# A change to a kernel

A Trainium2 kernel in Tile for eight cores. Each change is traced through the code before it is run; then its result is given, and at the end why.

## The inputs

From the reference program:

~~~python
D_MODEL = 1024
BATCH = 1
SEQ = 512
DEPTH = 1
CONV_C = 1024
CONV_W = 31
FOX_HEADS = 16
FOX_HD = 64
FOX_W = FOX_HEADS * FOX_HD
Q_BLOCK = 128
IN_SPLITS = (CONV_C, CONV_C, FOX_W, FOX_W, FOX_W, FOX_HEADS, D_MODEL, D_MODEL)
IN_COLS = sum(IN_SPLITS)
PEER_HEADS = 8
PEER_NKEYS = 128
PEER_EXPERTS = PEER_NKEYS * PEER_NKEYS
PEER_DK = 256
PEER_TOPK = 16
PEER_CHUNK = 128
EPS = 1e-6
NEG = -1e30
kernel_name = "hybrid_conv_fox_peer_block"
_drawn_inputs = setup_float32
def setup_float32(seed: int = 0) -> dict:
    key = jax.random.key(0)
    ks = jax.random.split(key, 20)
    f32 = jnp.float32
    D = D_MODEL
    nrm = lambda k, shape, s: jax.random.normal(k, shape, f32) * s
    return {
        "x": nrm(ks[0], (BATCH, SEQ, D), 1.0),
        "norm1_g": 1.0 + nrm(ks[1], (D,), 0.02),
        "w_in": nrm(ks[2], (D, IN_COLS), D ** -0.5),
        "conv_w": nrm(ks[3], (CONV_W, CONV_C), CONV_W ** -0.5),
        "conv_b": nrm(ks[4], (CONV_C,), 0.02),
        "conv_ln_g": 1.0 + nrm(ks[5], (CONV_C,), 0.02),
        "conv_ln_b": nrm(ks[6], (CONV_C,), 0.02),
        "w_conv_out": nrm(ks[7], (CONV_C, D), CONV_C ** -0.5),
        "fox_bf": 1.0 + 4.0 * jax.random.uniform(ks[8], (FOX_HEADS,), f32),
        "w_fox_out": nrm(ks[9], (FOX_W, D), FOX_W ** -0.5),
        "w_out": nrm(ks[10], (D, D), D ** -0.5),
        "norm2_g": 1.0 + nrm(ks[11], (D,), 0.02),
        "peer_wq": nrm(ks[12], (D, PEER_HEADS * PEER_DK), D ** -0.5),
        "peer_k1": nrm(ks[13], (PEER_HEADS, PEER_NKEYS, PEER_DK // 2), (PEER_DK // 2) ** -0.5),
        "peer_k2": nrm(ks[14], (PEER_HEADS, PEER_NKEYS, PEER_DK // 2), (PEER_DK // 2) ** -0.5),
        "peer_u": nrm(ks[15], (PEER_EXPERTS, D), D ** -0.5),
        "peer_v": nrm(ks[16], (PEER_EXPERTS, D), PEER_HEADS ** -0.5),
        "normf_g": 1.0 + nrm(ks[17], (D,), 0.02),
    }
def setup_float32(seed=0):
    import zlib
    import numpy as np
    out = dict(_drawn_inputs(seed))
    spreads = {}
    factors = {'norm1_g': 2.818,
     'conv_ln_g': 11.544,
     'conv_ln_b': 12.207,
     'normf_g': 8.245,
     'conv_b': 5.343,
     'norm2_g': 4.913}
    for name, (base, spread) in spreads.items():
        noise = np.random.default_rng([zlib.crc32(name.encode()), seed]).standard_normal(out[name].shape)
        drawn = base * np.exp(spread * noise) if base else spread * noise
        out[name] = __import__('jax').numpy.asarray(drawn.astype(out[name].dtype))
    for name, factor in factors.items():
        out[name] = (out[name] * factor).astype(out[name].dtype)
    return out
def setup_inputs():
    return {k: jnp.asarray(v).astype(jnp.bfloat16) for k, v in setup_float32(0).items()}
~~~

## The kernel

This version passes the check below.

~~~python
from contextlib import ExitStack
import concourse.bass as bass
import concourse.tile as tile
from concourse import mybir
ALL = ("core_a", "core_b", "hbm")
BF = mybir.dt.bfloat16
F32 = mybir.dt.float32
U32 = mybir.dt.uint32
AF = mybir.ActivationFunctionType
OP = mybir.AluOpType
AX = mybir.AxisListType
def input_shard_spec():
    return {
        "conv_w": (None, ALL),
        "conv_b": (ALL,),
        "fox_bf": (ALL,),
        "peer_wq": (None, ALL),
        "peer_k1": (ALL, None, None),
        "peer_k2": (ALL, None, None),
        "peer_u": (ALL, None),
        "peer_v": (ALL, None),
    }
def bc(ap, shape):
    return ap.to_broadcast(shape)
def kernel(tc, ins, outs):
    nc = tc.nc
    with nc.allow_low_precision(reason="bf16 matmul operands"), ExitStack() as es:
        E = mybir.EngineType
        es.enter_context(tc.manual_schedule(engines={E.PE, E.Activation, E.DVE, E.SP}))
        _body(tc, nc, ins, outs[0], es)
def _body(tc, nc, ins, out, es):
    D, T, P = 1024, 512, 128
    EPS = 1e-6
    x = ins["x"].rearrange("b s d -> (b s) d")
    w_in = ins["w_in"]
    group = [list(range(8))]
    keep = es.enter_context(tc.sbuf_pool(name="keep", bufs=1))
    snd_g = keep.tile([P, 8, 64], BF, name="snd_g")
    rcv_g = keep.tile([P, 8, 64], BF, name="rcv_g")
    snd_m = keep.tile([P, 8, 64], BF, name="snd_m")
    rcv_m = keep.tile([P, 8, 64], BF, name="rcv_m")
    snd_c = keep.tile([P, 8, 64], BF, name="snd_c")
    rcv_c = keep.tile([P, 8, 64], BF, name="rcv_c")
    snd_o = keep.tile([P, T], BF, name="snd_o")
    rcv_o = keep.tile([P, 8, T], BF, name="rcv_o")
    h2T = [keep.tile([P, 4, 64], BF, name=f"h2T{h}") for h in range(2)]
    h2all = [keep.tile([P, 8, 4, 64], BF, name=f"h2all{h}") for h in range(2)]
    scr = keep.tile([1, 8, 8], BF, name="scr")
    col = es.enter_context(ExitStack())
    ctx = {}
    ctx["cc"] = col.enter_context(tc.collective(
        replica_groups=group, shared_outs=[rcv_c[:], rcv_g[:], rcv_m[:], rcv_o[:], h2all[0][:], h2all[1][:]], sems=6))
    sem = list(ctx["cc"].sems)
    def send(k, dst, src, **pat):
        inc = ctx["cc"].remote_dma_broadcast_einops(dst[:], src, remote_sem=sem[k], **pat)
        return lambda: ctx["cc"].wait_inc(sem[k], inc, acquire=[dst[:]])
    late = es.enter_context(tc.sbuf_pool(name="late", bufs=1, side="right"))
    prestk = es.enter_context(ExitStack())
    pre = prestk.enter_context(tc.sbuf_pool(name="pre", bufs=1, side="right"))
    mid = es.enter_context(ExitStack())
    mp = mid.enter_context(tc.sbuf_pool(name="mid", bufs=1))
    early = es.enter_context(ExitStack())
    ep = early.enter_context(tc.sbuf_pool(name="early", bufs=1, side="right"))
    nc.scalar.preload_act_table_set("natural_log_exp_and_others")
    xt = [ep.tile([P, D], BF, name=f"xt{i}") for i in range(4)]
    for i in range(4):
        nc.sync.dma_start(out=xt[i][:], in_=x[i * P:(i + 1) * P, :])
    ident = keep.tile([P, P], BF, name="ident")
    nc.gpsimd.memset(ident[:], 0.0)
    nc.gpsimd.affine_select(out=ident[:], in_=ident[:], pattern=[[-1, P]], compare_op=OP.not_equal,
                            fill=1.0, base=0, channel_multiplier=1)
    g1row = keep.tile([8, P], BF, name="g1row")
    nc.scalar.dma_start(out=g1row[:], in_=ins["norm1_g"].rearrange("(k p) -> k p", p=P))
    def wcol(t, off, n, k0=0, k1=8):
        nc.sync.dma_start(out=t, in_=w_in[k0 * P:k1 * P, bass.ds(pid * n + off, n)].rearrange("(k p) c -> p k c", p=P))
    pid = nc.sync.partition_id()
    wt = {}
    def wproj(nm, off, ks=((0, 8),)):
        wt[nm] = ep.tile([P, 8, P], BF, name="w_" + nm)
        for k0, k1 in ks:
            wcol(wt[nm][:, k0:k1], off, P, k0, k1)
    halves = ((0, 4), (4, 8))
    wproj("q", 2048, halves)
    w_v = ep.tile([P, 8, 130], BF, name="w_v")
    wcol(w_v[:, :, 128:130], 5120, 2)
    for k0, k1 in halves:
        wcol(w_v[:, k0:k1, 0:128], 4096, P, k0, k1)
    wproj("k", 3072, halves)
    wproj("ag", 1024)
    wproj("av", 0)
    wproj("ga", 5136)
    wproj("gb", 6160)
    x_own = keep.tile([64, D], BF, name="x_own")
    nc.sync.dma_start(out=x_own[:], in_=x[bass.ds(pid * 64, 64), :])
    wco = mp.tile([P, 8, D], BF, name="wco")
    wfo = mp.tile([P, 8, P], BF, name="wfo")
    wo = mp.tile([P, 8, D], BF, name="wo")
    def big(t, nm, k0=0, k1=8):
        for k in range(k0, k1):
            nc.sync.dma_start(out=t[:, k, :], in_=ins[nm][k * P:(k + 1) * P, :])
    nc.sync.dma_start(out=wfo[:], in_=ins["w_fox_out"][:, bass.ds(pid * P, P)].rearrange("(k p) c -> p k c", p=P))
    big(wco, "w_conv_out")
    wq = keep.tile([P, 8, 256], BF, name="wq")
    kn = keep.tile([P, 2, P], BF, name="kn")
    gf = keep.tile([P, P], BF, name="gf")
    DEPS = D * EPS
    deps = keep.tile([P, 1], F32, name="deps")
    nc.vector.memset(deps[:], DEPS)
    cwrow = keep.tile([32, P], BF, name="cwrow")
    nc.gpsimd.dma_start(out=cwrow[0:31, :], in_=ins["conv_w"][:, :])
    nc.gpsimd.dma_start(out=cwrow[31:32, :], in_=ins["conv_b"][:].unsqueeze(0))
    bfb = keep.tile([P, 2], BF, name="bfb")
    nc.gpsimd.dma_start(out=bfb[:], in_=ins["fox_bf"][:].unsqueeze(0).to_broadcast([P, 2]))
    crow = keep.tile([24, P], BF, name="crow")
    for i, nm in enumerate(["norm2_g", "conv_ln_g", "conv_ln_b"]):
        nc.gpsimd.dma_start(out=crow[i * 8:i * 8 + 8, :], in_=ins[nm].rearrange("(k p) -> k p", p=P))
    warm = keep.tile([P, 512], BF, name="warm")
    nc.vector.memset(warm[:], 0.0)
    ones = keep.tile([P, P], BF, name="ones")
    nc.vector.memset(ones[:], 1.0)
    tri = keep.tile([P, 2, P], BF, name="tri")
    nc.gpsimd.memset(tri[:], -1.0)
    nc.gpsimd.affine_select(out=tri[:, 0, :], in_=tri[:, 0, :], pattern=[[1, P]], compare_op=OP.is_ge,
                            fill=0.0, base=0, channel_multiplier=-1)
    cmask = keep.tile([P, P], BF, name="cmask")
    nc.gpsimd.memset(cmask[:], 0.0)
    nc.gpsimd.affine_select(out=cmask[:], in_=cmask[:], pattern=[[-1, P]], compare_op=OP.is_ge,
                            fill=-1e30, base=0, channel_multiplier=1)
    iou = keep.tile([P, P], U32, name="iou")
    nc.gpsimd.iota(iou[:], pattern=[[1, P]], base=0, channel_multiplier=0)
    iota2 = keep.tile([P, P, 2], BF, name="iota2")
    nc.gpsimd.tensor_copy(iota2[:], bc(iou[:].unsqueeze(2), [P, P, 2]))
    M7, M14 = 0xFFFFFF80, 0xFFFFC000
    cst = keep.tile([P, 2], U32, name="cst")
    nc.vector.memset(cst[:, 0:1], M7)
    nc.vector.memset(cst[:, 1:2], M14)
    c3 = ep.tile([P, 4, 38], BF, name="c3")
    nc.gpsimd.memset(c3[:], 0.0)
    selb = keep.tile([38, 2, P], BF, name="selb")
    sela = keep.tile([38, 2], BF, name="sela")
    ps = es.enter_context(tc.psum_pool(name="ps", bufs=1))
    def acc(shape=(P, 512), dt=F32, tag="acc", bufs=4):
        return ps.tile(list(shape), dt, tag=tag, bufs=bufs, name="ps_" + tag)
    def trp(shape, dt=BF):
        return ps.tile(list(shape), dt, tag="tr", bufs=2, name="ps_tr")
    pw = acc()
    for _ in range(5):
        nc.tensor.matmul(pw[:], warm[:, 0:P], warm[:], start=True, stop=True)
    g1s = keep.tile([P, 8], F32, name="g1s")
    g1p = trp([P, 8])
    nc.tensor.transpose(g1p[:], g1row[:], ident[0:8, 0:8])
    nc.vector.tensor_scalar(g1s[:], g1p[:], 32.0, None, OP.mult)
    hT = ep.tile([P, 8, T], BF, name="hT")
    for i in range(4):
        pxa, pxb = trp([P, 5, P]), acc((P, 3, P), BF)
        for k in range(8):
            nc.tensor.transpose(pxa[:, k, :] if k < 5 else pxb[:, k - 5, :], xt[i][:, k * P:(k + 1) * P], ident[:])
        ts = slice(i * P, (i + 1) * P)
        nc.vector.tensor_tensor(hT[:, 0:5, ts], pxa[:], bc(g1s[:, 0:5].unsqueeze(2), [P, 5, P]), OP.mult)
        for k in range(5, 8):
            nc.scalar.activation(hT[:, k, ts], pxb[:, k - 5, :], AF.Copy, scale=g1s[:, k:k + 1])
    rt = ep.tile([P, 4], F32, name="rt")
    for i in range(4):
        sq = ep.tile([P, D], BF, name="sqx", tag="tmp2", bufs=2)
        if i % 2 == 0:
            nc.vector.scalar_tensor_tensor(sq[:], xt[i][:], 1.0, xt[i][:], OP.mult, OP.mult, accum_out=rt[:, i:i + 1])
        else:
            nc.scalar.activation(sq[:], xt[i][:], AF.Square, accum_out=rt[:, i:i + 1])
    for o in (0, 32):
        r = slice(o, o + 6)
        nc.gpsimd.tensor_add(sela[r], ident[r, o:o + 2], ident[r, o + 2:o + 4])
        nc.gpsimd.tensor_add(sela[r], sela[r], ident[r, o + 4:o + 6])
        nc.gpsimd.tensor_copy(selb[r], bc(sela[r].unsqueeze(2), [6, 2, P]))
    nc.scalar.activation(rt[:], rt[:], AF.Ln, bias=deps[:])
    nc.scalar.activation(rt[:], rt[:], AF.Exp, scale=-0.5)
    def proj(w, p_=None, c=slice(0, T), ks=(0, 8)):
        p_ = p_ or acc()
        for k in range(*ks):
            nc.tensor.matmul(p_[:, c], w[:, k, :], hT[:, k, c], start=(k == 0), stop=(k == 7))
        return p_
    qT = ep.tile([P, T], BF, name="qT")
    kT = ep.tile([P, T], BF, name="kT")
    pq = acc()
    for c0, c1, k0, k1 in ((0, 256, 0, 4), (256, 384, 0, 4), (0, 384, 4, 8), (384, 512, 0, 8)):
        for k in range(k0, k1):
            nc.tensor.matmul(pq[:, c0:c1], wt["q"][:, k, :], hT[:, k, c0:c1], start=(k == 0 and c0 == 0),
                             stop=(k == 7 and c1 == 512))
    vv = ep.tile([P, 4, P], BF, name="vv")
    fz = ep.tile([P, 4, 2], F32, name="fz")
    pvs = [acc((P, 2, 130)), acc((P, 2, 130))]
    for k0, k1 in halves:
        for t in range(4):
            for k in range(k0, k1):
                nc.tensor.matmul(pvs[t // 2][:, t % 2, :], hT[:, k, t * P:(t + 1) * P], w_v[:, k, :],
                                 start=(k + t % 2 == 0), stop=(k == 7 and t % 2 == 1))
    cps = trp([P, 32])
    nc.tensor.transpose(cps[:], cwrow[:], ident[0:32, 0:32])
    for t in range(4):
        nc.vector.scalar_tensor_tensor(fz[:, t, :], pvs[t // 2][:, t % 2, 128:130], rt[:, t:t + 1], bfb[:], OP.mult, OP.add)
    fn = ep.tile([P, 4, 2], F32, name="fn")
    nc.vector.scalar_tensor_tensor(fn[:], fz[:], -1.0, fz[:], OP.mult, OP.min)
    rh = ep.tile([P, 2, 4], F32, name="rh")
    rhb = ep.tile([P, 4], BF, name="rhb")
    nc.vector.tensor_copy(rhb[:], rt[:])
    nc.vector.tensor_tensor(rh[:, 1], rt[:], rhb[:], OP.subtract)
    dgr = ep.tile([P, 2, 4, P], BF, name="dgr")
    for i in range(4):
        nc.vector.tensor_scalar(dgr[:, 0, i], ident[:], rt[:, i:i + 1], None, OP.mult)
        nc.gpsimd.tensor_scalar(dgr[:, 1, i], ident[:], rh[:, 1, i:i + 1], 1.0, OP.mult, OP.mult)
    NV, NA = 5, 5
    NP = NV + NA
    cw = keep.tile([P, 31], F32, name="cw")
    cb = keep.tile([P, 1], F32, name="cb")
    dg = ep.tile([P, 31 - NP, P], BF, name="dg")
    def vcopy(t):
        nc.scalar.activation(vv[:, t, :], pvs[t // 2][:, t % 2, 0:128], AF.Copy, scale=rt[:, t:t + 1])
    vcopy(0)
    nc.scalar.activation(fn[:], fn[:], AF.Exp)
    nc.scalar.activation(fn[:], fn[:], AF.Ln, bias=1.0)
    vcopy(1)
    vcopy(2)
    vcopy(3)
    nc.scalar.preload_act_table_set("exp_and_others")
    fl = ep.tile([P, 4, 2], F32, name="fl")
    nc.vector.scalar_tensor_tensor(fl[:], fz[:], 0.0, fn[:], OP.min, OP.subtract)
    def split3(dst, src):
        nc.vector.tensor_copy(dst[:, :, 0, :], src[:])
        nc.vector.tensor_tensor(src[:], src[:], dst[:, :, 0, :], OP.subtract)
        nc.vector.tensor_copy(dst[:, :, 1, :], src[:])
        nc.vector.tensor_tensor(dst[:, :, 2, :], src[:], dst[:, :, 1, :], OP.subtract)
    l3 = ep.tile([P, 4, 3, 2], BF, name="l3")
    split3(l3, fl)
    nc.vector.tensor_scalar(cw[:], cps[:, 0:31], 0.5, None, OP.mult)
    nc.vector.tensor_copy(cb[:], cps[:, 31:32])
    for k in range(31 - NP):
        nc.gpsimd.tensor_scalar(dg[:, k, :], ident[:], cw[:, NP + k:NP + k + 1], 1.0, OP.mult, OP.mult)
    pk = proj(wt["k"])
    prb = ps.tile([P, T], F32, tag="po", bufs=1, name="ps_o")
    for a in range(2):
        nc.tensor.matmul(prb[:], ones[:], dgr[:, a].rearrange("p i q -> p (i q)"), start=(a == 0), stop=(a == 1))
    rb = ep.tile([P, T], F32, name="rb")
    nc.scalar.copy(rb[:], prb[:])
    pcum = acc((P, 4, 6), tag="sm", bufs=1)
    for i in range(4):
        for a in range(i + 1):
            nc.tensor.matmul(pcum[:, i, :], tri[:, 0 if a == i else 1, :], l3[:, a].rearrange("p s h -> p (s h)"),
                             start=(a == 0), stop=(a == i))
    cs = ep.tile([P, 4, 2], F32, name="cs")
    nc.vector.reduce_sum(cs[:], pcum[:].rearrange("p i (s h) -> p i h s", h=2), AX.X)
    split3(c3[:, :, 0:6].rearrange("p i (s h) -> p i s h", h=2), cs)
    nc.vector.tensor_copy(c3[:, :, 32:38], c3[:, :, 0:6])
    nc.vector.scalar_tensor_tensor(qT[:], pq[:], 0.125, rb[:], OP.mult, OP.mult)
    nc.vector.tensor_tensor(kT[:], pk[:], rb[:], OP.mult)
    pag = proj(wt["ag"], trp([P, T], F32), ks=(0, 6))
    pn = trp([38, T])
    for i in range(4):
        nc.tensor.transpose(pn[:, i * P:(i + 1) * P], c3[:, i], ident[:])
    ncp = ep.tile([38, T], BF, name="ncp")
    nc.scalar.copy(ncp[:], pn[:])
    proj(wt["ag"], pag, ks=(6, 8))
    g2s = keep.tile([P, 8], F32, name="g2s")
    lgs = keep.tile([P, 8], F32, name="lgs")
    lbs = keep.tile([P, 8], F32, name="lbs")
    zc = ep.tile([P, T + 30], BF, name="zc")
    nc.gpsimd.memset(zc[:, 0:30], 0.0)
    tg = ep.tile([P, T], F32, name="tg", tag="tmp2", bufs=2)
    cacc = ep.tile([P, T], F32, name="cacc")
    pcvs = []
    def conv_v(k0, k1):
        for k in range(k0, k1):
            if k == 0:
                nc.vector.tensor_scalar(cacc[:], zc[:, 0:T], cw[:, 0:1], cb[:], OP.mult, OP.add)
            else:
                nc.vector.scalar_tensor_tensor(cacc[:], zc[:, k:k + T], cw[:, k:k + 1], cacc[:], OP.mult, OP.add)
    def conv_p(k0, k1):
        if k0 == 0:
            pcvs.append(acc(tag="sm", bufs=1))
        for k in range(k0, k1):
            nc.tensor.matmul(pcvs[0][:], dg[:, k, :], zc[:, NP + k:NP + k + T], start=(k == 0), stop=(k == 30 - NP))
    pacc = []
    def conv_a(n):
        for _ in range(n):
            k = NV + len(pacc)
            tp = ep.tile([P, T], F32, name="tp", bufs=3)
            nc.scalar.activation(tp[:], zc[:, k:k + T], AF.Copy, scale=cw[:, k:k + 1])
            if pacc:
                nc.gpsimd.tensor_tensor(tp[:], tp[:], pacc[-1][:], OP.add)
            pacc.append(tp)
    po = []
    prs = {}
    def att_m(p):
        qt = 3 - p
        N = (qt + 1) * P
        sps = [acc(), acc()]
        hh = [slice(0, 64), slice(64, 128)]
        for h in range(2):
            nc.tensor.matmul(sps[h][:, 0:N], qT[hh[h], qt * P:(qt + 1) * P], kT[hh[h], 0:N], start=True, stop=False)
        for h in range(2):
            nc.tensor.matmul(sps[h][:, 0:N], selb[h * 32:h * 32 + 6, h, :], ncp[h * 32:h * 32 + 6, 0:N], start=False, stop=False)
        for h in range(2):
            nc.tensor.matmul(sps[h][:, qt * P:N], ident[:], cmask[:], start=False, stop=True)
        prs[p] = (sps, None)
    def att_x(p):
        N = (4 - p) * P
        sps = prs[p][0]
        nm = ep.tile([P, 2], F32, name="nm", bufs=2)
        for h in range(2):
            nc.vector.tensor_reduce(nm[:, h:h + 1], sps[h][:, 0:N], AX.X, OP.max, negate=True)
        prs[p] = (sps, nm)
    def att_s(p):
        att_m(p)
        att_x(p)
    rss = {}
    def att_e(p):
        N = (4 - p) * P
        sps, nm = prs[p]
        rss[p] = ep.tile([P, 2], F32, name="rs", bufs=2)
        prs[p] = []
        for h in range(2):
            pr = ep.tile([P, T], BF, name="pr", bufs=4)
            nc.scalar.activation(pr[:, 0:N], sps[h][:, 0:N], AF.Exp, bias=nm[:, h:h + 1], accum_out=rss[p][:, h:h + 1])
            prs[p].append(pr)
    def att_n(p, hs=(0, 1)):
        N = (4 - p) * P
        for h in hs:
            nc.vector.reciprocal(rss[p][:, h:h + 1], rss[p][:, h:h + 1])
            nc.vector.tensor_scalar(prs[p][h][:, 0:N], prs[p][h][:, 0:N], rss[p][:, h:h + 1], None, OP.mult)
    pts_ = {}
    def att_t(p, hs=(0, 1)):
        qt = 3 - p
        N = (qt + 1) * P
        pts_.setdefault(p, [])
        for h in hs:
            pt = trp([P, T])
            for kt in range(qt + 1):
                nc.tensor.transpose(pt[:, kt * P:(kt + 1) * P], prs[p][h][:, kt * P:(kt + 1) * P], ident[:])
            pts = ep.tile([P, T], BF, name="pts", bufs=4)
            if h and p < 3:
                nc.vector.tensor_copy(pts[:, 0:N], pt[:, 0:N])
            else:
                nc.scalar.copy(pts[:, 0:N], pt[:, 0:N])
            pts_[p].append(pts)
    def att_v(p):
        qt = 3 - p
        if p == 0:
            po.append(ps.tile([P, T], F32, tag="po", bufs=1, name="ps_o"))
        for kt in range(qt + 1):
            for h in range(2):
                hs = slice(h * 64, h * 64 + 64)
                nc.tensor.matmul(po[0][hs, qt * P:(qt + 1) * P], vv[:, kt, hs], pts_[p][h][:, kt * P:(kt + 1) * P],
                                 start=(kt == 0), stop=(kt == qt))
    tgb = ep.tile([P, T], F32, name="tgb", tag="tmp2", bufs=2)
    def gate_out(dst, p_):
        nc.vector.tensor_tensor(dst, p_[:], rb[:], OP.mult)
    ln = {}
    def ln_a():
        mps = acc((P, 64), tag="sm", bufs=1)
        for k in range(8):
            nc.tensor.matmul(mps[:], ones[:], rcv_c[:, k, :], start=(k == 0), stop=(k == 7))
        mean = pre.tile([P, 64], F32, name="mean")
        nc.vector.tensor_scalar(mean[:], mps[:], 1.0 / D, None, OP.mult)
        xc = pre.tile([P, 8, 64], F32, name="xc", tag="f", bufs=2)
        nc.vector.tensor_tensor(xc[:], rcv_c[:], bc(mean[:].unsqueeze(1), [P, 8, 64]), OP.subtract)
        xq = pre.tile([P, 8, 64], BF, name="xq")
        nc.scalar.activation(xq[:], xc[:], AF.Square)
        xc2 = pre.tile([P, 8, 64], F32, name="xc2", tag="f", bufs=2)
        nc.gpsimd.tensor_tensor(xc2[:], xc[:], bc(lgs[:].unsqueeze(2), [P, 8, 64]), OP.mult)
        ln["xc"], ln["xq"] = xc2, xq
    def ln_b():
        vps = acc((P, 64), tag="sm", bufs=1)
        for k in range(8):
            nc.tensor.matmul(vps[:], ones[:], ln["xq"][:, k, :], start=(k == 0), stop=(k == 7))
        rstd = pre.tile([P, 64], F32, name="rstd")
        nc.scalar.activation(rstd[:], vps[:], AF.Ln, bias=deps[:])
        nc.scalar.activation(rstd[:], rstd[:], AF.Exp, scale=-0.5)
        ln["rstd"] = rstd
    def ln_c():
        xc, rstd = ln["xc"], ln["rstd"]
        nc.vector.tensor_tensor(xc[:], xc[:], bc(rstd[:].unsqueeze(1), [P, 8, 64]), OP.mult)
        for h in range(2):
            c = slice(4 * h, 4 * h + 4)
            nc.vector.tensor_tensor(xc[:, c], xc[:, c], bc(lbs[:, c].unsqueeze(2), [P, 4, 64]), OP.add)
    def ln_d():
        xc = ln["xc"]
        ex = pre.tile([P, 8, 64], F32, name="ex", tag="f", bufs=2)
        ln["yT"] = []
        for h in range(2):
            c = slice(4 * h, 4 * h + 4)
            nc.scalar.activation(ex[:, c], xc[:, c], AF.Tanh)
            yT = pre.tile([P, 4, 64], BF, name=f"yT{h}")
            nc.vector.scalar_tensor_tensor(yT[:], ex[:, c], 1.0, xc[:, c], OP.add, OP.mult)
            ln["yT"].append(yT)
    UT = [keep.tile([P, 8, P], BF, name=f"UT{j}") for j in range(16)]
    U3 = ins["peer_u"].rearrange("(j p) d -> p j d", p=P)
    def uload(j):
        nc.sync.dma_start(out=UT[j][:].rearrange("p k e -> p (k e)"), in_=U3[:, j, :])
    uts = {}
    def utr(j, bs=(0, 1)):
        uts.setdefault(j, [])
        for b in bs:
            if j % 2 == 0:
                pt = acc((P, 4, P), BF)
            elif b == 0:
                pt = trp([P, 4, P])
            else:
                pt = ps.tile([P, 4, P], BF, tag="po", bufs=1, name="ps_o")
            for k in range(4):
                nc.tensor.transpose(pt[:, k, :], UT[j][:, b * 4 + k, :], ident[:])
            uts[j].append(pt)
    def uev(j, engs=(0, 1)):
        for b in range(2):
            if engs[b] is None:
                continue
            if engs[b]:
                nc.scalar.copy(UT[j][:, 4 * b:4 * b + 4, :], uts[j][b][:])
            else:
                nc.vector.tensor_copy(UT[j][:, 4 * b:4 * b + 4, :], uts[j][b][:])
    def after(k, ap):
        nc.sync.dma_start(out=scr[0:1, k, :], in_=ap)
    s16 = keep.tile([P, 240], BF, name="s16")
    nc.gpsimd.memset(s16[:], 0.0)
    nc.gpsimd.tensor_copy(s16[:, 112:128], ident[:, 0:16])
    for r in range(1, 8):
        nc.gpsimd.tensor_add(s16[:, 112:128], s16[:, 112:128], ident[:, r * 16:(r + 1) * 16])
    quad = keep.tile([P, 8, 16], F32, name="quad")
    nc.gpsimd.tensor_copy(quad[:], bc(s16[:, 112:128].unsqueeze(1), [P, 8, 16]))
    quadb = keep.tile([P, 8, 16], BF, name="quadb")
    nc.gpsimd.tensor_copy(quadb[:], quad[:])
    nc.vector.tensor_tensor(tg[:], pag[:], rb[:], OP.mult)
    nc.scalar.activation(tg[:], tg[:], AF.Tanh, scale=0.5)
    att_s(0)
    pav = proj(wt["av"], ps.tile([P, T], F32, tag="po", bufs=1, name="ps_o"))
    att_e(0)
    nc.vector.scalar_tensor_tensor(tg[:], tg[:], 1.0, rb[:], OP.add, OP.mult)
    att_n(0, (0,))
    nc.vector.tensor_tensor(zc[:, 30:], tg[:], pav[:], OP.mult)
    att_n(0, (1,))
    att_s(1)
    att_t(0, (0,))
    conv_p(0, 4)
    att_t(0, (1,))
    att_e(1)
    uload(0)
    uload(1)
    big(wo, "w_out", 0, 5)
    att_m(2)
    att_v(0)
    conv_v(0, 1)
    conv_a(3)
    att_n(1)
    att_x(2)
    conv_p(4, 7)
    conv_v(1, 2)
    att_t(1)
    att_e(2)
    conv_a(1)
    att_n(2)
    att_s(3)
    conv_p(7, 10)
    att_v(1)
    att_t(2)
    att_e(3)
    conv_v(2, 3)
    conv_a(1)
    conv_p(10, 15)
    att_n(3)
    conv_v(3, 5)
    att_v(2)
    att_t(3)
    conv_p(15, 31 - NP)
    nc.vector.tensor_tensor(cacc[:], cacc[:], pacc[-1][:], OP.add)
    nc.vector.tensor_tensor(snd_c[:], pcvs[0][:].rearrange("p (s t) -> p s t", s=8), cacc[:].rearrange("p (s t) -> p s t", s=8), OP.add)
    w_c = send(0, rcv_c, snd_c[:], rearrange="R p S t -> S p R t")
    att_v(3)
    nc.scalar.copy(snd_o[:], po[0][:])
    w_o = send(2, rcv_o, snd_o[:], repeat="R p t -> S p R t")
    nc.scalar.preload_act_table_set("natural_log_exp_and_others")
    cpg = trp([P, 24])
    nc.tensor.transpose(cpg[:], crow[:], ident[0:24, 0:24])
    nc.vector.tensor_scalar(g2s[:], cpg[:, 0:8], 32.0, None, OP.mult)
    nc.vector.tensor_scalar(lgs[:], cpg[:, 8:16], 16.0, None, OP.mult)
    nc.vector.tensor_scalar(lbs[:], cpg[:, 16:24], 0.5, None, OP.mult)
    xps = trp([P, 8, 64])
    for k in range(8):
        nc.tensor.transpose(xps[:, k, :], x_own[:, k * P:(k + 1) * P], ident[0:64, 0:64])
    xoT = pre.tile([P, 8, 64], BF, name="xoT")
    nc.vector.tensor_copy(xoT[:], xps[:])
    after(1, snd_o[0:1, 0:8])
    uload(2)
    pga = proj(wt["ga"])
    w_c()
    ln_a()
    gate_out(snd_g[:].rearrange("p s t -> p (s t)"), pga)
    w_g = send(1, rcv_g, snd_g[:], rearrange="R p S t -> S p R t")
    after(3, snd_g[0:1, 0, 0:8])
    uload(3)
    uload(4)
    big(wo, "w_out", 5, 7)
    pgb = proj(wt["gb"], ks=(0, 7))
    ln_b()
    proj(wt["gb"], pgb, ks=(7, 8))
    gate_out(tgb[:], pgb)
    w_o()
    nc.scalar.preload_act_table_set("exp_and_others")
    ln_c()
    ln_d()
    after(2, ln["yT"][0][0:1, 0, 0:8])
    big(wo, "w_out", 7, 8)
    nc.sync.dma_start(out=wq[:], in_=ins["peer_wq"].rearrange("(k p) c -> p k c", p=P))
    nc.sync.dma_start(out=kn[:, 0], in_=ins["peer_k1"][0])
    nc.sync.dma_start(out=kn[:, 1], in_=ins["peer_k2"][0])
    for j in range(5, 10):
        uload(j)
    pyb = acc()
    for k in range(8):
        nc.tensor.matmul(pyb[:], wfo[:, k, :], rcv_o[:, k, :], start=(k == 0), stop=(k == 7))
    nc.scalar.activation(tgb[:], tgb[:], AF.Tanh, scale=0.5)
    nc.vector.scalar_tensor_tensor(snd_m[:].rearrange("p s t -> p (s t)"), tgb[:], 1.0, pyb[:], OP.add, OP.mult)
    w_m = send(5, rcv_m, snd_m[:], rearrange="R p S t -> S p R t")
    early.close()
    utr(1)
    utr(0, (0,))
    w_g()
    tgg = pre.tile([P, 8, 64], BF, name="tgg")
    nc.scalar.activation(tgg[:], rcv_g[:], AF.Tanh, scale=0.5)
    uev(1, (0, 1))
    uev(0, (1, None))
    yT = ln["yT"]
    pya = [acc((P, 4, 64)), acc((P, 4, 64))]
    for h in range(2):
        for m in range(8):
            for k in range(4):
                nc.tensor.matmul(pya[m // 4][:, m % 4, :], wco[:, 4 * h + k, m * P:(m + 1) * P], yT[h][:, k, :],
                                 start=(h + k + m % 4 == 0), stop=(h + k + m % 4 == 7))
    utr(0, (1,))
    utr(2, (0,))
    w_m()
    ma = pre.tile([P, 8, 64], F32, name="ma", tag="f", bufs=2)
    mix = [pre.tile([P, 4, 64], BF, name=f"mix{h}") for h in range(2)]
    for h in range(2):
        c = slice(4 * h, 4 * h + 4)
        nc.vector.scalar_tensor_tensor(ma[:, c], tgg[:, c, :], 1.0, pya[h][:], OP.add, OP.mult)
        nc.vector.tensor_add(mix[h][:], ma[:, c], rcv_m[:, c])
    uev(0, (None, 1))
    uev(2, (1, None))
    nc.scalar.preload_act_table_set("natural_log_exp_and_others")
    px = [acc((P, 4, 64)), acc((P, 4, 64))]
    x2 = late.tile([P, 8, 64], F32, name="x2")
    junk = pre.tile([P, 8, 64], BF, name="junk")
    def pxmm(b, h):
        for m in range(4 * b, 4 * b + 4):
            for k in range(4):
                nc.tensor.matmul(px[b][:, m % 4, :], wo[:, 4 * h + k, m * P:(m + 1) * P], mix[h][:, k, :],
                                 start=(h + k + m % 4 == 0), stop=(h + k + m % 4 == 7))
    pxmm(0, 0)
    pxmm(1, 0)
    for b in range(2):
        pxmm(b, 1)
        c = slice(4 * b, 4 * b + 4)
        nc.vector.scalar_tensor_tensor(x2[:, c], px[b][:], 0.5, xoT[:, c], OP.mult, OP.add)
        nc.scalar.activation(junk[:, c], x2[:, c], AF.Square)
    mid.close()
    vp = es.enter_context(tc.sbuf_pool(name="vp", bufs=1, reuse_waits="tile"))
    V = [vp.tile([P, D], BF, name=f"V{j}") for j in range(16)]
    grcv = [vp.tile([P, 8, 16, 16], BF, name=f"grcv{i}") for i in range(4)]
    utr(2, (1,))
    uev(2, (None, 1))
    utr(3, (0,))
    pp = acc((P, 64), tag="sm", bufs=1)
    for k in range(8):
        if k == 4:
            utr(3, (1,))
        nc.tensor.matmul(pp[:], ones[:], junk[:, k, :], start=(k == 0), stop=(k == 7))
    rr = late.tile([P, 64], F32, name="rr")
    x2g = late.tile([P, 8, 64], F32, name="x2g")
    nc.vector.tensor_tensor(x2g[:], x2[:], bc(g2s[:].unsqueeze(2), [P, 8, 64]), OP.mult)
    uev(3, (0, 0))
    utr(4)
    nc.scalar.activation(rr[:], pp[:], AF.Ln, bias=deps[:])
    nc.scalar.activation(rr[:], rr[:], AF.Exp, scale=-0.5)
    w_h = []
    for h in range(2):
        c = slice(4 * h, 4 * h + 4)
        nc.vector.tensor_tensor(h2T[h][:], x2g[:, c], bc(rr[:].unsqueeze(1), [P, 4, 64]), OP.mult)
        w_h.append(send((3, 4)[h], h2all[h], h2T[h][:], repeat="R p k t -> S p R k t"))
        if h == 0:
            utr(5)
            uev(5, (None, 0))
    uev(4, (1, 1))
    after(0, h2T[1][0:1, 0, 0:8])
    for j in range(10, 16):
        uload(j)
    x2s = late.tile([P, 2, 4, 8, 16], BF, name="x2s")
    x2v = x2[:].rearrange("p q (i t) -> p i q t", i=4)
    nc.gpsimd.tensor_copy(x2s[:, 0], x2v)
    nc.gpsimd.tensor_tensor(x2s[:, 1], x2v, x2s[:, 0], OP.subtract)
    uev(5, (0, None))
    for j in range(6, 10):
        utr(j)
        uev(j, (1, 0))
    ptk = trp([P, 2, P])
    for a in range(2):
        nc.tensor.transpose(ptk[:, a, :], kn[:, a, :], ident[:])
    kTT = late.tile([P, 2, P], BF, name="kTT")
    nc.vector.tensor_copy(kTT[:], ptk[:])
    w_h[0]()
    pqq = [acc(), acc()]
    for a in range(2):
        for k in range(4):
            nc.tensor.matmul(pqq[a][:], wq[:, k, a * P:(a + 1) * P], h2all[0][:, :, k, :], start=(k == 0), stop=False)
    w_h[1]()
    col.close()
    prestk.close()
    fin = es.enter_context(tc.sbuf_pool(name="fin", bufs=1, side="right", reuse_waits="tile"))
    rcv_e = fin.tile([P, 3, 64], BF, name="rcv_e")
    parts = ((0, 512), (512, 384), (896, 128))
    prcv = [fin.tile([P, 8, P], BF, name=f"prcv{i}") for i in range(3)]
    prcv.append([fin.tile([P, n], BF, name=f"prcv3{o}") for o, n in parts])
    orcv = [fin.tile([P, D], BF, name=f"orcv{i}") for i in range(3)]
    orcv.append([fin.tile([P, 512], BF, name=f"orcv3{h}") for h in range(2)])
    aT = fin.tile([P, 16, 4, P], BF, name="aT")
    ctx["cc"] = col.enter_context(tc.collective(
        replica_groups=group, shared_outs=[rcv_e[:], *[t[:] for t in grcv], *[t[:] for t in [*prcv[:3], *prcv[3]]], *[t[:] for t in [*orcv[:3], *orcv[3]]]],
        sems=16))
    sem[5:] = list(ctx["cc"].sems)
    qTT = late.tile([P, 2, 512], BF, name="qTT")
    for a in range(2):
        for k in range(4, 8):
            nc.tensor.matmul(pqq[a][:], wq[:, k, a * P:(a + 1) * P], h2all[1][:, :, k - 4, :], start=False, stop=(k == 7))
        if a:
            nc.scalar.copy(qTT[:, a, :], pqq[a][:])
        else:
            nc.vector.tensor_copy(qTT[:, a, :], pqq[a][:])
    nc.scalar.preload_act_table(AF.Gelu_apprx_tanh)
    for j in range(16):
        nc.sync.dma_start(out=V[j][:], in_=ins["peer_v"][j * P:(j + 1) * P, :])
    for h in range(8):
        nc.sync.dma_start(out=gf[h * 16:(h + 1) * 16, :],
                          in_=ins["normf_g"][h * P:(h + 1) * P].unsqueeze(0).to_broadcast([16, P]))
    def hu(j):
        pa = acc((P, 8, 64))
        for k in range(8):
            nc.tensor.matmul(pa[:], UT[j][:, k, :], h2all[k // 4][:, :, k % 4, :], start=(k == 0), stop=(k == 7))
        nc.scalar.activation(aT[:, j].rearrange("p i (r t) -> p i r t", r=8),
                             pa[:].rearrange("p r (i t) -> p i r t", i=4), AF.Gelu_apprx_tanh)
    hu(0)
    sc = fin.tile([P, 4, 2, P], F32, name="sc")
    for b in range(2):
        psc = acc((P, 2, 2, P))
        for i in range(2):
            for a in range(2):
                nc.tensor.matmul(psc[:, i, a, :], qTT[:, a, (2 * b + i) * P:(2 * b + i + 1) * P], kTT[:, a, :],
                                 start=True, stop=True)
        nc.vector.scalar_tensor_tensor(
            sc[:, 2 * b:2 * b + 2].rearrange("p i a n -> p (i a) n").bitcast(U32),
            psc[:].rearrange("p i a n -> p (i a) n").bitcast(U32), cst[:, 0:1],
            bc(iou[:].unsqueeze(1), [P, 4, P]), OP.bitwise_and, OP.bitwise_or)
    v16 = late.tile([P, 4, 2, 16], F32, name="v16")
    sc2 = fin.tile([P, 4, 2, P], F32, name="sc2")
    for i in range(4):
        for a in range(2):
            nc.vector.max(v16[:, i, a, 0:8], sc[:, i, a, :])
            nc.vector.match_replace(sc2[:, i, a, :], v16[:, i, a, 0:8], sc[:, i, a, :], -3e38)
            nc.vector.max(v16[:, i, a, 8:16], sc2[:, i, a, :])
    m1 = late.tile([P, 4], F32, name="m1")
    nc.vector.scalar_tensor_tensor(m1[:], v16[:, :, 0, 0], 1.0, v16[:, :, 1, 0], OP.add, OP.add)
    va = late.tile([P, 4, 16], F32, name="va")
    nc.vector.tensor_tensor(va[:], v16[:, :, 0, :], bc(m1[:].unsqueeze(2), [P, 4, 16]), OP.subtract)
    ib = late.tile([P, 4, 2, 16], U32, name="ib")
    nc.vector.tensor_scalar(ib[:, :, 0, :], v16[:, :, 0, :].bitcast(U32), 127, 7, OP.bitwise_and, OP.logical_shift_left)
    nc.vector.tensor_scalar(ib[:, :, 1, :], v16[:, :, 1, :].bitcast(U32), 127, None, OP.bitwise_and)
    NC = 50
    cand = late.tile([P, 4, NC], F32, name="cand")
    cidx = late.tile([P, 4, NC], U32, name="cidx")
    o = 0
    for a0, na, nb in ((0, 1, 16), (1, 1, 8), (2, 1, 5), (3, 1, 4), (4, 1, 3), (5, 3, 2), (8, 8, 1)):
        n = na * nb
        for dst, sa, sb, op in ((cand, va[:], v16[:, :, 1, :], OP.add), (cidx, ib[:, :, 0, :], ib[:, :, 1, :], OP.bitwise_or)):
            d = dst[:, :, o:o + n]
            if na == 1:
                i0, i1 = bc(sa[:, :, a0:a0 + 1], [P, 4, nb]), sb[:, :, 0:nb]
            elif nb == 1:
                i0, i1 = sa[:, :, a0:a0 + na], bc(sb[:, :, 0:1], [P, 4, na])
            else:
                d = d.rearrange("p i (a b) -> p i a b", b=nb)
                i0, i1 = bc(sa[:, :, a0:a0 + na].unsqueeze(3), [P, 4, na, nb]), bc(sb[:, :, 0:nb].unsqueeze(2), [P, 4, na, nb])
            nc.vector.tensor_tensor(d, i0, i1, op)
        o += n
    nc.vector.scalar_tensor_tensor(cand[:].bitcast(U32), cand[:].bitcast(U32), cst[:, 1:2], cidx[:], OP.bitwise_and, OP.bitwise_or)
    c16 = late.tile([P, 4, 16], F32, name="c16")
    cand2 = late.tile([P, 4, NC], F32, name="cand2")
    for i in range(4):
        nc.vector.max(c16[:, i, 0:8], cand[:, i, :])
        nc.vector.match_replace(cand2[:, i, :], c16[:, i, 0:8], cand[:, i, :], -3e38)
        nc.vector.max(c16[:, i, 8:16], cand2[:, i, :])
    ek = late.tile([P, 4, 3, 16], BF, name="ek")
    ei = late.tile([P, 2, 4, 16], U32, name="ei")
    nc.vector.tensor_scalar(ei[:, 0], c16[:].bitcast(U32), 7, 127, OP.logical_shift_right, OP.bitwise_and)
    nc.vector.tensor_scalar(ei[:, 1], c16[:].bitcast(U32), 127, None, OP.bitwise_and)
    nc.vector.tensor_copy(ek[:, :, 0:2].rearrange("p i c k -> p c i k"), ei[:])
    ge = late.tile([P, 4, 16], F32, name="ge")
    nc.vector.tensor_tensor(ge[:], c16[:], bc(c16[:, :, 0:1], [P, 4, 16]), OP.subtract)
    def gates():
        nc.scalar.activation(ge[:], ge[:], AF.Exp)
        nc.scalar.preload_act_table(AF.Gelu_apprx_tanh)
        gs = late.tile([P, 4], F32, name="gs")
        nc.vector.reduce_sum(gs[:], ge[:], AX.X)
        nc.vector.reciprocal(gs[:], gs[:])
        nc.vector.tensor_tensor(ek[:, :, 2], ge[:], bc(gs[:].unsqueeze(2), [P, 4, 16]), OP.mult)
    esnd = late.tile([48, 8, 64], BF, name="esnd")
    def idx_send():
        pe = trp([48, T])
        for i in range(4):
            nc.tensor.transpose(pe[:, i * P:(i + 1) * P], ek[:, i].rearrange("p c k -> p (c k)"), ident[:])
        nc.vector.tensor_copy(esnd[:].rearrange("p s t -> p (s t)"), pe[:])
        send(5, rcv_e, esnd[:], rearrange="R (c k) S t -> S (R k) c t", sizes={"c": 3})()
    gw = {}
    def onehot(i):
        oa = fin.tile([P, 8, P, 2], BF, name="oa", bufs=2)
        ob = fin.tile([P, 8, P, 2], BF, name="ob", bufs=2)
        shp = [P, 8, P, 2]
        io = bc(iota2[:].unsqueeze(1), shp)
        e = [bc(rcv_e[:, c, i * 16:(i + 1) * 16].rearrange("p (b u) -> p b u", u=2).unsqueeze(2), shp) for c in range(3)]
        nc.vector.tensor_tensor(oa[:], io, e[1], OP.is_equal)
        nc.vector.tensor_tensor(ob[:], io, e[0], OP.is_equal)
        nc.vector.tensor_tensor(ob[:], ob[:], e[2], OP.mult)
        gw[i] = (oa, ob)
    def gmat(i):
        oa, ob = gw[i]
        gsn = fin.tile([P, 8, 16, 16], BF, name="gsn", bufs=2)
        gv = gsn[:].rearrange("p s j t -> p (s j) t")
        for tq in range(4):
            pg = trp([P, 4, P], F32) if tq % 2 else acc((P, 4, P))
            for u in range(4):
                t = tq * 4 + u
                nc.tensor.matmul(pg[:, u, :], oa[:, t // 2, :, t % 2], ob[:, t // 2, :, t % 2], start=True, stop=True)
            nc.scalar.copy(gv[:, :, tq * 4:tq * 4 + 4], pg[:].rearrange("p u e -> p e u"))
        gw[i] = send(6 + i, grcv[i], gsn[:], rearrange="R p S j t -> S p R j t")
    def gmul(i, j0=0, j1=16):
        if j0 == 0:
            gw[i]()
        av = aT[:, j0:j1, i, :].rearrange("p j (r t) -> p j r t", r=8)
        nc.vector.tensor_tensor(av, av, grcv[i][:, :, j0:j1].rearrange("p r j t -> p j r t"), OP.mult)
    psn = {}
    def vpart(i, o, n, mids={}):
        if o == 0:
            psn[i] = fin.tile([P, D], BF, name="psnd", bufs=2)
        pv_ = acc((P, n))
        for j in range(16):
            if j in mids:
                mids[j]()
            nc.tensor.matmul(pv_[:], aT[:, j, i, :], V[j][:, o:o + n], start=(j == 0), stop=(j == 15))
        if n == 128:
            nc.scalar.copy(psn[i][:, o:o + n], pv_[:])
        else:
            nh = 256 if n == 512 else 224
            nc.scalar.copy(psn[i][:, o:o + nh], pv_[:, 0:nh])
            nc.vector.tensor_copy(psn[i][:, o + nh:o + n], pv_[:, nh:n])
    def vsend(i, part=None):
        if part is None:
            gw[i] = send(10 + i, prcv[i], psn[i][:], rearrange="R (S t) (q f) -> S (q t) R f", sizes={"q": 8})
        else:
            o, n = parts[part]
            gw[3, part] = send((13, 18, 19)[part], prcv[3][part], psn[3][:, o:o + n], rearrange="R (S t) f -> S (R t) f")
    tl = {}
    def tail_a(i):
        py = trp([P, P], F32)
        for a in range(2):
            nc.tensor.matmul(py[:], x2s[:, a, i].rearrange("p q t -> p (q t)"), ident[:], start=(a == 0), stop=(a == 1 and i < 3))
        if i < 3:
            gw[i]()
            red = late.tile([P, P], F32, name="red", bufs=2)
            nc.vector.tensor_reduce(red[:], prcv[i][:].rearrange("p r f -> p f r"), AX.X, OP.add)
            y = late.tile([P, P], F32, name="y", bufs=2)
            nc.vector.tensor_tensor(y[:], py[:], red[:], OP.add)
            py = y
        else:
            for q in range(8):
                part, o = ((0, 0), (1, 4), (2, 7))[(q >= 4) + (q >= 7)]
                if q == o:
                    gw[3, part]()
                nc.tensor.matmul(py[:], s16[:, 112 - 16 * q:240 - 16 * q], prcv[3][part][:, (q - o) * P:(q - o + 1) * P],
                                 start=False, stop=(q == 7))
        jk = late.tile([P, P], BF, name="jk")
        st = late.tile([P, 1], F32, name="st", bufs=2)
        nc.scalar.activation(jk[:], py[:], AF.Square, accum_out=st[:])
        if i < 3:
            sth = late.tile([P, 2], BF, name="sth", bufs=2)
            nc.vector.tensor_copy(sth[:, 0:1], st[:])
            nc.vector.tensor_tensor(sth[:, 1:2], st[:], sth[:, 0:1], OP.subtract)
            st = sth
        tl[i] = (py, st)
    def tail_b(i):
        y, st = tl[i]
        pq_ = acc((P, 1), tag="sm", bufs=1)
        if i < 3:
            for a in range(2):
                nc.tensor.matmul(pq_[:], quadb[:].rearrange("p q m -> p (q m)"), st[:, a:a + 1], start=(a == 0), stop=(a == 1))
        else:
            nc.tensor.matmul(pq_[:], quad[:].rearrange("p q m -> p (q m)"), st[:], start=True, stop=True)
        rf = late.tile([P, 1], F32, name="rf", bufs=2)
        nc.scalar.activation(rf[:], pq_[:], AF.Ln, bias=deps[:])
        nc.scalar.activation(rf[:], rf[:], AF.Exp, scale=-0.5)
        osn = fin.tile([P, P], BF, name="osn", bufs=2)
        nc.vector.scalar_tensor_tensor(osn[:], y[:], rf[:], gfs[:], OP.mult, OP.mult)
        ov = out.rearrange("b (r i t) f -> (b i) r t f", r=8, i=4)[i]
        if i == 2:
            gw["o"] = (send(14 + i, orcv[i], osn[:], repeat="R (q t) f -> S (R t) (q f)", sizes={"q": 8}), ov)
        elif i < 3:
            send(14 + i, orcv[i], osn[:], repeat="R (q t) f -> S (R t) (q f)", sizes={"q": 8})()
            nc.sync.dma_start(out=ov, in_=orcv[i][:])
        else:
            ws = [send((17, 20)[h], orcv[3][h], osn[h * 64:h * 64 + 64], repeat="R (q t) f -> S (R t) (q f)", sizes={"q": 4})
                  for h in range(2)]
            for h in range(2):
                ws[h]()
                nc.sync.dma_start(out=ov[:, :, h * 512:h * 512 + 512], in_=orcv[3][h][:])
    for j in range(1, 5):
        hu(j)
    utr(10)
    uev(10, (1, 1))
    hu(5)
    utr(11)
    uev(11, (0, 0))
    gates()
    hu(6)
    utr(12)
    uev(12, (1, 1))
    hu(7)
    idx_send()
    utr(13)
    uev(13, (1, 1))
    hu(8)
    utr(14)
    uev(14, (1, 1))
    hu(9)
    utr(15)
    uev(15, (1, 1))
    onehot(0)
    hu(10)
    gmat(0)
    hu(11)
    onehot(1)
    hu(12)
    gmat(1)
    hu(13)
    onehot(2)
    hu(14)
    gmat(2)
    gmul(0, 0, 13)
    onehot(3)
    hu(15)
    gmul(0, 13, 16)
    nc.scalar.preload_act_table_set("natural_log_exp_and_others")
    gfs = keep.tile([P, P], F32, name="gfs")
    nc.vector.tensor_scalar(gfs[:], gf[:], 32.0, None, OP.mult)
    for i in range(1, 3):
        gmul(i)
    for i in range(3):
        vpart(i, 0, 512)
        if i > 0:
            tail_a(i - 1)
        else:
            gmat(3)
        vpart(i, 512, 512, {13: lambda: tail_b(i - 1)} if i > 0 else {})
        vsend(i)
        if i == 0:
            gmul(3)
    vpart(3, 0, 512, {10: lambda: tail_a(2)})
    vsend(3, 0)
    vpart(3, 512, 384, {3: lambda: tail_b(2)})
    vsend(3, 1)
    vpart(3, 896, 128)
    vsend(3, 2)
    gw["o"][0]()
    after(5, psn[3][0:1, 896:904])
    nc.sync.dma_start(out=gw["o"][1], in_=orcv[2][:])
    tail_a(3)
    tail_b(3)
~~~

## The check

Each version is built for the chip and then run in the instruction-level simulator with its race detector on. The run must end, and the outputs must be finite and agree with the reference within bounds. A version can fail by a data race, a semaphore race, a deadlock, NaN or inf, wrong values, a read of memory that it has not written, or a refusal by the build. The simulator fills memory that was never written with NaN and refuses most reads of bytes that still belong to an earlier tile. Tile gives a tile its slot at its first write; tiles of one tag take their slots in the order in which the code first writes them, while other ready work may be reordered; a deadlock over slots is found when the kernel is built.

## Change 1, to the kernel above

~~~diff
--- before.py
+++ after.py
@@ -207,11 +207,15 @@
     for i in range(4):
         nc.vector.tensor_scalar(dgr[:, 0, i], ident[:], rt[:, i:i + 1], None, OP.mult)
         nc.gpsimd.tensor_scalar(dgr[:, 1, i], ident[:], rh[:, 1, i:i + 1], 1.0, OP.mult, OP.mult)
-    NV, NA = 5, 5
+    NV, NA = 1, 4
     NP = NV + NA
+    NS = (31 - NP) // 2
     cw = keep.tile([P, 31], F32, name="cw")
     cb = keep.tile([P, 1], F32, name="cb")
-    dg = ep.tile([P, 31 - NP, P], BF, name="dg")
+    dg = ep.tile([P, 31 - NP, 64], BF, name="dg")
+    cw2 = keep.tile([P, 31 - NP], BF, name="cw2")
+    id64 = keep.tile([P, 64], BF, name="id64")
+    nc.gpsimd.tensor_add(id64[:], ident[:, 0:64], ident[:, 64:128])
     def vcopy(t):
         nc.scalar.activation(vv[:, t, :], pvs[t // 2][:, t % 2, 0:128], AF.Copy, scale=rt[:, t:t + 1])
     vcopy(0)
@@ -232,8 +236,13 @@
     split3(l3, fl)
     nc.vector.tensor_scalar(cw[:], cps[:, 0:31], 0.5, None, OP.mult)
     nc.vector.tensor_copy(cb[:], cps[:, 31:32])
-    for k in range(31 - NP):
-        nc.gpsimd.tensor_scalar(dg[:, k, :], ident[:], cw[:, NP + k:NP + k + 1], 1.0, OP.mult, OP.mult)
+    nc.vector.tensor_copy(cw2[0:64], cw[0:64, NP:31])
+    for a in range(2):
+        nc.vector.tensor_copy(cw2[64:128].rearrange("p (j a) -> p j a", a=2)[:, :, a],
+                              cw[64:128, NP:31].rearrange("p (j a) -> p j a", a=2)[:, :, 1 - a])
+    for k0, k1 in ((0, 8), (8, 31 - NP)):
+        nc.gpsimd.tensor_tensor(dg[:, k0:k1, :], bc(id64[:].unsqueeze(1), [P, k1 - k0, 64]),
+                                bc(cw2[:, k0:k1].unsqueeze(2), [P, k1 - k0, 64]), OP.mult)
     pk = proj(wt["k"])
     prb = ps.tile([P, T], F32, tag="po", bufs=1, name="ps_o")
     for a in range(2):
@@ -272,27 +281,47 @@
                 nc.vector.tensor_scalar(cacc[:], zc[:, 0:T], cw[:, 0:1], cb[:], OP.mult, OP.add)
             else:
                 nc.vector.scalar_tensor_tensor(cacc[:], zc[:, k:k + T], cw[:, k:k + 1], cacc[:], OP.mult, OP.add)
-    def conv_p(k0, k1):
-        if k0 == 0:
-            pcvs.append(acc(tag="sm", bufs=1))
-        for k in range(k0, k1):
-            nc.tensor.matmul(pcvs[0][:], dg[:, k, :], zc[:, NP + k:NP + k + T], start=(k == 0), stop=(k == 30 - NP))
-    pacc = []
+    def conv_p(j0, j1):
+        if j0 == 0:
+            pcvs.extend([acc(tag="sm", bufs=1), acc()])
+        for j in range(j0, j1):
+            for h in range(2):
+                hs = slice(h * 64, h * 64 + 64)
+                o = NP + 2 * j + 1
+                nc.tensor.matmul(pcvs[h][:], dg[hs, 2 * j:2 * j + 2, :].rearrange("p s c -> p (s c)"), zc[hs, o:o + T],
+                                 start=(j == 0), stop=(j == NS - 1))
+    pacc = [cacc]
     def conv_a(n):
         for _ in range(n):
-            k = NV + len(pacc)
+            k = NV + len(pacc) - 1
             tp = ep.tile([P, T], F32, name="tp", bufs=3)
             nc.scalar.activation(tp[:], zc[:, k:k + T], AF.Copy, scale=cw[:, k:k + 1])
-            if pacc:
-                nc.gpsimd.tensor_tensor(tp[:], tp[:], pacc[-1][:], OP.add)
+            nc.gpsimd.tensor_tensor(tp[:], tp[:], pacc[-1][:], OP.add)
             pacc.append(tp)
+    def conv_s():
+        f = pacc[-1]
+        bs = ep.tile([P, T], F32, name="bs")
+        for h in range(2):
+            hs, ho = slice(h * 64, h * 64 + 64), slice(64 - h * 64, 128 - h * 64)
+            nc.scalar.copy(bs[hs], pcvs[h][ho])
+            nc.vector.tensor_tensor(f[hs, 1:T], f[hs, 1:T], pcvs[h][hs, 0:T - 1], OP.add)
+        nc.vector.tensor_tensor(snd_c[:].rearrange("p s t -> p (s t)"), f[:], bs[:], OP.add)
     po = []
     prs = {}
     def att_m(p):
         qt = 3 - p
         N = (qt + 1) * P
+        hh = [slice(0, 64), slice(64, 128)]
+        if p >= 2:
+            sp = acc((P, 2, N))
+            sps = [sp[:, 0, :], sp[:, 1, :]]
+            for h in range(2):
+                nc.tensor.matmul(sps[h], qT[hh[h], qt * P:(qt + 1) * P], kT[hh[h], 0:N], start=True, stop=False)
+                nc.tensor.matmul(sps[h], selb[h * 32:h * 32 + 6, h, :], ncp[h * 32:h * 32 + 6, 0:N], start=False, stop=False)
+                nc.tensor.matmul(sps[h][:, qt * P:N], ident[:], cmask[:], start=False, stop=True)
+            prs[p] = (sps, None)
+            return
         sps = [acc(), acc()]
-        hh = [slice(0, 64), slice(64, 128)]
         for h in range(2):
             nc.tensor.matmul(sps[h][:, 0:N], qT[hh[h], qt * P:(qt + 1) * P], kT[hh[h], 0:N], start=True, stop=False)
         for h in range(2):
@@ -438,6 +467,7 @@
     att_s(1)
     att_t(0, (0,))
     conv_p(0, 4)
+    conv_v(0, 1)
     att_t(0, (1,))
     att_e(1)
     uload(0)
@@ -445,12 +475,10 @@
     big(wo, "w_out", 0, 5)
     att_m(2)
     att_v(0)
-    conv_v(0, 1)
-    conv_a(3)
+    conv_a(2)
     att_n(1)
     att_x(2)
     conv_p(4, 7)
-    conv_v(1, 2)
     att_t(1)
     att_e(2)
     conv_a(1)
@@ -460,17 +488,13 @@
     att_v(1)
     att_t(2)
     att_e(3)
-    conv_v(2, 3)
     conv_a(1)
-    conv_p(10, 15)
+    conv_p(10, NS)
     att_n(3)
-    conv_v(3, 5)
     att_v(2)
+    conv_s()
+    w_c = send(0, rcv_c, snd_c[:], rearrange="R p S t -> S p R t")
     att_t(3)
-    conv_p(15, 31 - NP)
-    nc.vector.tensor_tensor(cacc[:], cacc[:], pacc[-1][:], OP.add)
-    nc.vector.tensor_tensor(snd_c[:], pcvs[0][:].rearrange("p (s t) -> p s t", s=8), cacc[:].rearrange("p (s t) -> p s t", s=8), OP.add)
-    w_c = send(0, rcv_c, snd_c[:], rearrange="R p S t -> S p R t")
     att_v(3)
     nc.scalar.copy(snd_o[:], po[0][:])
     w_o = send(2, rcv_o, snd_o[:], repeat="R p t -> S p R t")
~~~

### Trace

1. Hunks in order.
   - Constants become NV, NA = 1, 4, with NP = 5 and NS = 13. `dg` becomes [P, 26, 64]. `cw2` and `id64` are new in `keep`.
   - `cw2` is filled by three DVE copies, and `dg` by two GpSimd products.
   - `conv_p` makes two half-channel matmuls per tap pair, into one `sm` tile and one `acc` tile. `pacc` starts as `[cacc]`. `conv_s` and `bs` are new. For p >= 2 `att_m` packs both heads into one `acc` tile.
   - Call sites: `conv_v(0, 1)` comes earlier, `conv_a` is called as 2+1+1, `conv_p` ends at NS, and `conv_s` and the send of `snd_c` stand before `att_t(3)`.

2. Tap coverage. `conv_v(0, 1)` gives tap 0 with the bias `cb`. In `conv_a`, `k = NV + len(pacc) - 1` gives 1, 2, 3, 4 over four calls. That leaves 5..30, which is 26 taps or 13 pairs. `conv_p` runs (0,4), (4,7), (7,10), (10,13), with start at j=0 and stop at j=12. Each tap occurs once.

3. Do the weights hold what the matmul needs? `id64` row p has its 1 at p mod 64.
   - Rows 0-63: `cw2[p, k] = cw[p, 5+k]`.
   - Rows 64-127: the a loop swaps each pair, so column 2j holds tap 6+2j and column 2j+1 holds tap 5+2j.
   - `dg` is that value times 1. It has the same bf16 rounding of `cw` as the old diagonal, made one step earlier.
   - `cw` is written just above the copies, and `ident` long before. The pieces (0,8) and (8,26) cover all columns. The GpSimd operands are all in SBUF.

4. Shift arithmetic, h=0. The lhsT is [64, 128], the rhs is `zc[0:64, 6+2j : 6+2j+512]`. At j=0 it is 6:518; at j=6, 18:530; at j=12, 30:542, which ends exactly at T+30.
   - Output rows 64-127 hold tap 6+2j at time t for channels 0-63.
   - Rows 0-63 hold tap 5+2j times zc[6+2j+t], which is that tap's value for time t+1.
   - `conv_s` adds `pcvs[0][0:64, 0:511]` to `f[0:64, 1:512]`, and copies rows 64-127 to `bs[0:64]`. Both match.

5. Is time 0 of the odd taps lost? It needs zc[5+2j], whose largest index is 29. `nc.gpsimd.memset(zc[:, 0:30], 0.0)` makes all of them zero, so nothing is missing.

6. h=1. The swap puts tap 6+2j in output rows 0-63 and tap 5+2j in rows 64-127. `conv_s` copies `pcvs[1][0:64]` to `bs[64:128]` and adds rows 64-127, shifted, to `f[64:128, 1:]`. All 128 rows of `bs` are written before the final add reads them.

7. Operand rules in `conv_s`. The ACT copy reads PSUM from partition 64 and writes SBUF at 0, or the reverse, over 64 partitions. The Trainium skill does not say that input and output must share a start; its held() model for VectorE keeps the two start quadrants apart. The DVE adds have one PSUM input each, fp32, at 4-byte multiples, and `f` and the PSUM slice start in one quadrant.

8. Row tiles in `conv_p`. h=0 uses rows 0-63 and h=1 rows 64-127, which may run together. The Trainium skill's PSUM page says that writes from different row tiles into one bank collide. Here `pcvs[0]` is in `sm` and `pcvs[1]` in `acc`: two live tiles, two banks. Each bank receives from one row tile only.

9. Packed `att_m`. For p=2, N=256 and [P, 2, 256] fp32 is 2048 bytes, one bank; for p=3 it is 1024. Does head 1's start destroy head 0? By the skill a first matmul clears the bank's bits but not its data. Head 0 has finished all three matmuls by then, and head 1's columns are disjoint. No later matmul accumulates on head 0, so the sums survive.

10. Could heads in one bank collide as row tiles? Head 0 ends with the full K=128 `ident`/`cmask` matmul, so rows 0-63 and rows 64-127 never run side by side: a whole-array matmul lies between. Within head 1, K=64 at row 64 is followed by K=6 at row 32 into the same bank. The measured collision concerns row tiles of one tiling mode, and these are 64-row and 32-row tiles. The unpacked version also sends this pair to one bank, with one matmul between; adjacency is the new part and keeps a small doubt.

11. Readers of the packed bank. ACT's Exp on head 0 could meet DVE's max on head 1 in one bank. Both go through one tile, and same-bank accesses of two engines within a tensor are serialized. DVE does not wait on that Exp, so there is no cycle. The same ordering covers the ACT and DVE reads of each `pcvs` tile.

12. `acc` slots, four. `att_s(0)` takes two, `att_s(1)` two, and the conv tile waits for a slot that `att_e(0)` frees; `att_e(0)` stands earlier on ACT and depends on no later PE work. `att_m(2)` takes the other freed slot: 2+1+1 = 4. `att_m(3)` takes one after `att_e(1)`. The conv tile ends in `conv_s`, before `pga`. `sm` goes from `pcum` to `pcvs[0]` to `mps`, as earlier. No cycle appears.

13. `tp` has three slots and four tiles. The fourth needs tp1, which is last read by the GpSimd add into tp2; that add depends only on `cacc` and earlier ACT work. `conv_v(0, 1)` writes `cacc` before `conv_a(2)` is traced. `f` is tp4, and its add precedes `conv_s` by dependency.

14. Space. In `ep`, `dg` falls from 5376 to 3328 and `bs` adds 2048: net 0. `keep` gains 128 + 64 padded. The late phase adds up to about 71360 (`keep`) + 17632 (`late`) + 49152 (`vp`) + 70528 (`fin`) = 208672 bytes, against about 212,800 usable. It fits with about 4,100 to spare.

15. Moved send. `snd_c` is written whole by the last DVE add of `conv_s`, then sent on `sem[0]`. The order of sends 0, 2, 1 stays, and `w_c()` still precedes `ln_a`. No increment count changes.

16. Weighing. No fault survives. The riskiest new access is the two heads in one bank, closed by finishing head 0 with a full-array matmul before `start=True` of head 1; a smaller doubt is the ACT copy across partition halves. The shifted taps are closed by the 30 zero columns. The forecast is that the version passes.

Verdict before the run: it passes the check (chance of passing: 85 in 100).

### Result

The version failed with a data race.

~~~text
concourse.bass_interp.WorkerRaceCondition: Worker process crashed during simulation: 1 (exit code 1), 2 (exit code 1), 3 (exit code 1), 4 (exit code 1), 5 (exit code 1), 6 (exit code 1), 7 (exit code 1), 8 (exit code 1)
Worker 1 raised bass_rust.PsumBankConflict: PSUM bank conflict (core 0): PE WRITE(ps_acc_577) and the earlier PE WRITE(ps_acc_577) both use PSUM bank 2, partitions 0-31, and nothing orders them: the earlier instruction is PE instruction #320 and engine PE is only synchronized with PE instructions through #274. PSUM collision: two Tensor Engine matmuls from different row tiles (stationary operands at SBUF partitions 0 and 64, tiling mode 64x128) write the same PSUM bank quadrant (partitions 0-127 and 0-127) without ordering. The PE array runs different row tiles of one tiling mode concurrently; [cut]
Prior Instruction I-578 :  PE Matmult out=[dt.float32@ps_acc_577_set:[[512, 128], [1, 256]]] in=[dt.bfloat16@kT_302_set:[[512, 64], [1, 256]], dt.bfloat16@qT_301_set+128:[[512, 64], [1, 128]]] start_tensor_calc=True stop_tensor_calc=False tile_size=(64, 128) tile_position=(0, 0) ldweights=False  layer=timed_kernel
Current Instruction I-581 :  PE Matmult out=[dt.float32@ps_acc_577_set+256:[[512, 128], [1, 256]]] in=[dt.bfloat16@kT_302_set+32768:[[512, 64], [1, 256]], dt.bfloat16@qT_301_set+32896:[[512, 64], [1, 128]]] start_tensor_calc=True stop_tensor_calc=False tile_size=(64, 128) tile_position=(64, 0) ldweights=False  layer=timed_kernel
Prior Instruction Traceback:
File "kernel.py", line 30, in kernel
_body(tc, nc, ins, outs[0], es)
File "kernel.py", line 476, in _body
att_m(2)
File "kernel.py", line 319, in att_m
nc.tensor.matmul(sps[h], qT[hh[h], qt * P:(qt + 1) * P], kT[hh[h], 0:N], start=True, stop=False)
~~~

## Trying a fix

In `att_m(2)` the new branch makes one tile, `sp = acc((P, 2, N))`, PSUM bank 2. I-578 is head 0's q/k matmul: `tile_size=(64, 128)`, position (0, 0). I-579 and I-580 are its `selb` and `ident` matmuls; I-581 is head 1's q/k matmul at position (64, 0), 256 columns further in that bank. Both outputs cover partitions 0-127. Step 10 took the full-array I-580 for a separator, but the detector does not count it as synchronization: PE is ordered only through #274, and the earlier write is #320. Disjoint columns do not help. The packed tile set this off, and `att_m(3)` repeats it. Each head needs its own bank, as in the branch for p < 2. A wait or an explicit drain between the heads would stall PE. `conv_p` already keeps its row tiles in two banks.

~~~diff
--- before.py
+++ after.py
@@ -313,13 +313,4 @@
         N = (qt + 1) * P
         hh = [slice(0, 64), slice(64, 128)]
-        if p >= 2:
-            sp = acc((P, 2, N))
-            sps = [sp[:, 0, :], sp[:, 1, :]]
-            for h in range(2):
-                nc.tensor.matmul(sps[h], qT[hh[h], qt * P:(qt + 1) * P], kT[hh[h], 0:N], start=True, stop=False)
-                nc.tensor.matmul(sps[h], selb[h * 32:h * 32 + 6, h, :], ncp[h * 32:h * 32 + 6, 0:N], start=False, stop=False)
-                nc.tensor.matmul(sps[h][:, qt * P:N], ident[:], cmask[:], start=False, stop=True)
-            prs[p] = (sps, None)
-            return
         sps = [acc(), acc()]
         for h in range(2):
~~~

Each head gets its own bank for every p. The new risk is the four `acc` slots: the conv tile holds one until `conv_s`. `att_m(2)` takes one freed by `att_e(0)` and one by `att_e(1)`; `att_m(3)` takes one from `att_e(1)` and one from `att_e(2)`. Each stands earlier and needs no later PE work, so no deadlock appears. SBUF is unchanged. A hidden fault in `conv_s` or its values remains possible, but a pass is likelier. Chance of passing: 86 in 100.

The patched version passed the check.

The run confirms that one `acc()` tile per head closes the reported conflict and that four `acc` slots suffice, with no later fault behind it in the simulator; the patched version was not run on a chip. It cures the fault by separating the banks and adds no wait between the heads. It gives up the one-bank packing: `att_m(2)` and `att_m(3)` again take two slots each. The rest of the change stays.

## Why change 1 failed

The deciding rule is in the message and on the Trainium skill's PSUM page: different row tiles of one tiling mode must not write one bank and quadrant unordered. Tile gives two such TensorE writes queue order only. Before the change, each head's own `acc()` tile kept them apart. The skill measured error 1004 or wrong sums for such writes. What a chip does with the full-array matmul in between was not tried here.

The trace in hindsight. Step 10 went wrong. It asked the right question and closed it with "a whole-array matmul lies between", although the skill's PSUM page leaves it to software to synchronize row tiles. The tile positions are readable from `hh`: 0 and 64, one 64-row mode, one bank. Step 8 had applied that very rule to `pcvs` and found two banks; for `sp` the same count gives one. Step 16 repeats the error when it calls this access closed by that matmul and finds that no fault survives.

Step 10 instead kept its doubt for the 64-row and 6-row pair inside head 1, which the message does not name and which the patched version, too, sends to one bank. Step 9's accumulation argument, about cleared bits, stands but does not bear on concurrent writes.

Step 12 counted slots for the packed form. The patched version needs two for `att_m(3)`: one that `att_e(1)` frees and one that `att_e(2)` frees, both earlier in the code, so `att_s(3)` could stay where it was.

To carry over. When a change packs matmuls whose stationary operands start at different partitions, such as 0 and 64, into one PSUM tile, check for equal tiling mode and a shared bank and quadrant. Do not count other matmuls between them on the same engine as an ordering.
